# A change to a kernel

A Trainium2 kernel in raw Bass. Each change is traced through the code before it is run; then its result is given, and at the end why.

## The inputs

From the reference program:

~~~python
D_MODEL = 1024
BATCH = 1
SEQ = 512
DEPTH = 2
N_EVEN = (DEPTH + 1) // 2
N_ODD = DEPTH // 2
D_FF = 2816
POOL_WINDOWS = (2, 4, 8, 16)
POOL_GROUPS = len(POOL_WINDOWS)
POOL_DIM = D_MODEL // 2
POOL_GROUP_DIM = POOL_DIM // POOL_GROUPS
MLA_HEADS = 8
QK_NOPE_DIM = D_MODEL // 16
QK_ROPE_DIM = D_MODEL // 32
QK_HEAD_DIM = QK_NOPE_DIM + QK_ROPE_DIM
V_HEAD_DIM = D_MODEL // 16
Q_LORA_RANK = 3 * D_MODEL // 8
KV_LORA_RANK = D_MODEL // 4
ROPE_THETA = 10000.0
Q_BLOCK = 128
MIX_IN_EVEN = POOL_DIM + Q_LORA_RANK + KV_LORA_RANK + QK_ROPE_DIM
MIX_OUT_EVEN = POOL_DIM + MLA_HEADS * V_HEAD_DIM
CONV_DIM = D_MODEL
CONV_WIDTH = 3
NORM_EPS = 1e-6
DEPTH_2 = 1
MIX_WIDTH = D_MODEL
FNET_WIDTH = MIX_WIDTH // 2
FNET_GROUPS = 4
FNET_GROUP_DIM = FNET_WIDTH // FNET_GROUPS
HEAD_DIM = 64
N_Q_HEADS = (MIX_WIDTH - FNET_WIDTH) // HEAD_DIM
N_KV_HEADS = 2
GQA_GROUP = N_Q_HEADS // N_KV_HEADS
ATTN_WIDTH = N_Q_HEADS * HEAD_DIM
KV_WIDTH = N_KV_HEADS * HEAD_DIM
GRID_W = 64
def setup_inputs(seed=0):
    out = dict(first_inputs(seed))
    for name, value in second_inputs(seed + 1).items():
        if name != "x":
            out[name + "_2"] = value
    return out
def setup_inputs(seed=0):
    import zlib
    import numpy as np
    out = dict(_drawn_inputs(seed))
    spreads = {}
    factors = {'a_q_a_norm': 8.0,
     'a_kv_a_norm': 5.697,
     'a_q_head_norm': 8.0,
     'a_k_head_norm': 8.0,
     'ffn1_norm_2': 4.35,
     'mix_norm_2': 3.957,
     'fnet_b_2': 29.45,
     'q_norm_2': 8.0,
     'k_norm_2': 8.0,
     'ffn2_norm_2': 4.732}
    for name, (base, spread) in spreads.items():
        noise = np.random.default_rng([zlib.crc32(name.encode()), seed]).standard_normal(out[name].shape)
        drawn = base * np.exp(spread * noise) if base else spread * noise
        out[name] = __import__('jax').numpy.asarray(drawn.astype(out[name].dtype))
    for name, factor in factors.items():
        out[name] = (out[name] * factor).astype(out[name].dtype)
    return out
~~~

## The kernel

This version passes the check below. Parts that the changes do not touch are left out, as marked.

~~~python
import math
from contextlib import ExitStack
import numpy as np
import concourse.bass as bass
from concourse import mybir
from concourse.alu_op_type import AluOpType as ALU
F = mybir.dt.float32
R = mybir.dt.float32r
ACT = mybir.ActivationFunctionType
AX = mybir.AxisListType.X
T = 512
D = 1024
KT = D // 128
EPS = 1e-6
CAP = 1024
N_RAW = 3
N_SPLIT = 3
AHEAD = 2
OUTS = {True: ((2, "after"), (5, "after")), False: ((2, "after"), (5, "after"))}
PUT = {True: 5, False: 5}
SCALE_ACT = {True: (1, 3), False: (1, 3)}
LOOK = {True: 8, False: 6}
FILL = {True: 0, False: 0}
FADD = {True: 2, False: 2}
PMORE = 3
SCALE_POOL = {True: (0, 1, 2, 3), False: (0, 1, 2)}
EARLY = {True: 2, False: 0}
COLS = {}
_at = 0
for _name, _n in (
    ("ffn1_0", 8), ("mix_0", 8), ("ffn2_0", 8), ("ffn1_1", 8), ("mix_1", 8), ("ffn2_1", 8),
    ("ffn1_2", 8), ("mix_2", 8), ("ffn2_2", 8), ("final", 8), ("qa", 3), ("kva", 2),
    ("pscale", 4), ("conv", 24), ("fb", 4), ("kqcol", 2), ("gq", 96), ("gk", 96), ("gq2", 64), ("gk2", 64),
    ("cos", 128), ("sin", 128), ("cos2", 256), ("sin2", 256), ("ident", 128), ("mask", 128), ("inv", 64),
):
    COLS[_name] = (_at, _at + _n)
    _at += _n
NCOLS = _at
class Queue:
    def __init__(self, sem):
        self.sem, self.count, self.items = sem, 0, []
    def __call__(self, fn, *waits, inc=True):
        self.items.append((fn, [w for w in flat(waits)], inc))
        if not inc:
            return None
        self.count += 1
        return (self.sem, self.count)
    def play(self, eng):
        seen = {}
        for fn, waits, inc in self.items:
            for sem, value in waits:
                if seen.get(id(sem), 0) < value:
                    eng.wait_ge(sem, value)
                    seen[id(sem)] = value
            ins = fn(eng)
            if inc is True:
                ins.then_inc(self.sem, 1)
def flat(waits):
    for w in waits:
        if w is None:
            continue
        if isinstance(w, list):
            yield from flat(w)
        else:
            yield w
class Ring:
    def __init__(self, items, first=()):
        self.items, self.next = items, 0
        self.tokens = [list(first) for _ in items]
        self.held = [False] * len(items)
        self.freed = [0] * len(items)
    def take(self):
        assert not all(self.held), "no buffer whose last user is named"
        i = min((n for n in range(len(self.items)) if not self.held[n]), key=lambda n: self.freed[n])
        self.held[i] = True
        waits, self.tokens[i] = self.tokens[i], []
        return i, self.items[i], waits
    def free(self, i, *tokens):
        self.held[i] = False
        self.next += 1
        self.freed[i] = self.next
        self.tokens[i] += list(tokens)
def build(nc, a, out):
    with ExitStack() as ctx:
        def sb(name, shape, dt, scope=ctx):
            return scope.enter_context(nc.sbuf_tensor(name, shape, dt))
        def sem(name):
            return ctx.enter_context(nc.semaphore(name))
# ... lines 89 to 93 left out
        X = sb("X", [128, KT, T], F)
        Xh = sb("Xh", [128, KT, T], R)
        Xl = sb("Xl", [128, KT, T], R)
# ... lines 97 to 108 left out
        acc = Ring([sb(f"acc{i}", [128, T], F) for i in range(2)])
# ... lines 110 to 112 left out
        banks = Ring([ctx.enter_context(nc.psum_tensor(f"bank{i}", [128, 512], F)) for i in range(8)])
        def col(name, i=0, n=1):
            c = COLS[name][0] + i
            return par[:, c:c + n]
        ident = col("ident", 0, 128)
        t_par, t_gain = (s_par, 16), (s_gain, 16)
        sp(lambda e: e.dma_start(gain0[:, :], a["par"][:, 0:KT]).then_inc(s_gain, 16), inc=False)
        def load_x(t):
            sp(lambda e: e.dma_start(X[:, t, :], a["xT"][t * 128:(t + 1) * 128, :]).then_inc(s_x[t], 16), inc=False)
        def load_par():
            sp(lambda e: e.dma_start(par[:, :], a["par"]).then_inc(s_par, 16), inc=False)
        t_ones = pool(lambda e: e.memset(ones[:, :], 1.0))
        t_half = pool(lambda e: e.memset(half[:, :], -0.5))
        def chunks(w, k0, k1, n0, n1, per=None):
            n = n1 - n0
            per = per or min(4, CAP // n)
            got = []
            for k in range(k0, k1, per * 128):
                top = min(k1, k + per * 128)
                full = (top - k) // 128
                parts = []
                if full:
                    parts.append((128, 0, full, w[k:k + full * 128, n0:n1].rearrange("(k p) n -> p k n", p=128)))
                if rest := (top - k) % 128:
                    src = w[k + full * 128:top, n0:n1].rearrange("(k p) n -> p k n", k=1)
                    parts.append((rest, full, 1, src))
                got.append((parts, n, full + (rest > 0)))
            return got
        def chunks_ffn(wg, wu, wd):
            f, got = wg.shape[1], []
            for n0 in range(0, f, 256):
                n1 = min(f, n0 + 256)
                got += chunks(wg, 0, D, n0, n1, 4) + chunks(wu, 0, D, n0, n1, 4)
            for n0 in range(0, D, 256):
                got += chunks(wd, 0, f, n0, n0 + 256)
            return got
        stream = []
        stream += chunks_ffn(a["ffn1_w_gate"][0], a["ffn1_w_up"][0], a["ffn1_w_down"][0])
        wi = a["a_w_in"][0]
        for n0, n1 in ((0, 256), (256, 512), (896, 1024), (1024, 1184), (512, 768), (768, 896)):
            stream += chunks(wi, 0, D, n0, n1, 8 if n1 - n0 == 128 else 4)
        stream += chunks(a["a_w_pool"][0].rearrange("g c d -> (g c) d"), 0, 512, 0, 128)
        for n0 in (0, 512):
            stream += chunks(a["a_w_kv_up"][0], 0, 256, n0, n0 + 512)
        stream += chunks(a["a_w_q_up"][0], 0, 384, 0, 288)
        for n0 in range(0, 128 * EARLY[True], 256):
            stream += chunks(a["a_w_out"][0], 0, 512, n0, n0 + 256)
        for n0, n1 in ((288, 576), (576, 768)):
# ... lines 161 to 164 left out
        for w in ("ffn2", "ffn1"):
            l = 0 if w == "ffn2" else 1
            stream += chunks_ffn(a[w + "_w_gate"][l], a[w + "_w_up"][l], a[w + "_w_down"][l])
        for m in range(KT):
            for part in (1, 2, 0):
                n0 = part * D + m * 128
                stream += chunks(a["c_w_in"][0], 0, D, n0, n0 + 128, 8)
        for n0 in range(0, D, 256):
            stream += chunks(a["c_w_out"][0], 0, D, n0, n0 + 256)
        stream += chunks_ffn(a["ffn2_w_gate"][1], a["ffn2_w_up"][1], a["ffn2_w_down"][1])
        stream += chunks_ffn(a["ffn1_w_gate_2"], a["ffn1_w_up_2"], a["ffn1_w_down_2"])
        for n0 in (1024, 512, 768, 0, 256):
            stream += chunks(a["w_in_2"], 0, D, n0, n0 + 256, 4)
        stream += chunks(a["dft_c"], 0, 128, 0, 256)
        stream += chunks(a["dft_cs"], 0, T, 0, T)
        stream += chunks(a["dft_ss"], 0, T, 0, T)
        stream += chunks(a["fnet_w_2"].rearrange("g c d -> (g c) d"), 0, 512, 0, 128)
        for k0 in (0, 512):
# ... lines 183 to 190 left out
        def fetch():
            n = pos["dma"]
            if n >= len(stream):
                return
            pos["dma"] += 1
            r = n % N_RAW
            parts, width, _ = stream[n]
            waits, raw_used[r] = raw_used[r], []
            for rows, k0, nk, src in parts:
                dst = raw[r][0:rows, k0 * width:(k0 + nk) * width].rearrange("p (k n) -> p k n", n=width)
                sp(lambda e, dst=dst, src=src, r=r: e.dma_start(dst, src).then_inc(s_raw[r], 16), waits, inc=False)
                raw_fill[r] += 16
            landed[n] = (s_raw[r], raw_fill[r])
# ... lines 204 to 222 left out
        def use_chunk():
            n = pos["use"]
            pos["use"] += 1
            while pos["split"] <= min(n + AHEAD, len(stream) - 1):
                split()
            _, width, nk = stream[n]
            s = n % N_SPLIT
            h = wh[s][:, :].rearrange("p (k n) -> p k n", n=width) if CAP % width == 0 else \
                wh[s][:, 0:nk * width].rearrange("p (k n) -> p k n", n=width)
            l = wl[s][:, :].rearrange("p (k n) -> p k n", n=width) if CAP % width == 0 else \
                wl[s][:, 0:nk * width].rearrange("p (k n) -> p k n", n=width)
            return h, l, nk, ready.pop(n)
        def chunk_done(token):
            split_used[(pos["use"] - 1) % N_SPLIT].append(token)
        def mm3(o, lh, ll, rh, rl, start, stop, *waits, inc=False, skip=False):
            pe(lambda e: e.matmul(o, ll, rh, start=start, stop=False, skip_group_check=skip), *waits, inc=False)
            pe(lambda e: e.matmul(o, lh, rl, start=False, stop=False, skip_group_check=skip), inc=False)
            return pe(lambda e: e.matmul(o, lh, rh, start=False, stop=stop, skip_group_check=skip), inc=inc)
        xs = {"tok": [None] * KT, "acc": None, "gain": None}
        x_split = [None] * KT
        x_used = []
        def square_into(src, n, cell, *waits):
            p = src.shape[0]
            if n == 0:
                i, buf, w = acc.take()
                tok = act(lambda e: e.activation(buf[0:p, :], src, ACT.Square), *waits, w)
                return (i, buf, tok)
            i, buf, prev = cell
            j, s, w = sq.take()
            t1 = act(lambda e: e.activation(s[0:p, :], src, ACT.Square), *waits, w)
            t2 = dve(lambda e: e.tensor_tensor(buf[:, :], buf[:, :], s[:, :], ALU.add), t1, prev)
            sq.free(j, t2)
            return (i, buf, t2)
        def x_ready(t, tok, gain):
            xs["tok"][t] = tok
            if gain is not None:
                g = col(gain, t)
                th = act(lambda e: e.activation(Xh[:, t, :], X[:, t, :], ACT.Copy, scale=g), tok, x_used, t_par)
                tl = dve(lambda e: e.scalar_tensor_tensor(Xl[:, t, :], X[:, t, :], g, Xh[:, t, :].bitcast(F),
                                                          ALU.mult, ALU.subtract), th, tok, x_used, t_par)
                x_split[t] = [th, tl]
            xs["acc"] = square_into(X[:, t, :], t, xs["acc"], tok)
        def token_stats(cells, n):
            b, bank, w = banks.take()
            got = []
            for c, (i, buf, tok) in enumerate(cells):
                for t in range(4):
                    tp = pe(lambda e, c=c, t=t, buf=buf: e.matmul(
                        bank[:, 4 * c + t:4 * c + t + 1], buf[:, t * 128:(t + 1) * 128], ones[:, 0:1],
                        start=True, stop=True), w, tok, t_ones)
                acc.free(i, tp)
            for c in range(len(cells)):
                k, v, wv = small.take()
                t1 = dve(lambda e, c=c, v=v: e.tensor_scalar(v[:, 0:4], bank[:, 4 * c:4 * c + 4], 1.0 / n[c], EPS,
                                                             ALU.mult, ALU.add), tp, wv)
                banks.free(b, t1)
                m, r4, wr = r4s.take()
                t2 = pool(lambda e, v=v, r4=r4: e.tensor_tensor(r4[:, :], v[:, 0:4], half[:, 0:4], ALU.pow),
                          t1, t_half, wr)
                small.free(k, t2)
                got.append((m, r4, t2))
            return got
        norm = {}
        def stats_a():
            [(m, r4, tok)] = token_stats([xs["acc"]], [D])
            i, dg, w = diag.take()
            tt = [dve(lambda e, t=t: e.tensor_scalar(dg[:, t * 128:(t + 1) * 128], ident, r4[:, t:t + 1], None,
                                                     ALU.mult), tok, w, t_par) for t in range(4)]
            norm["a"] = (i, dg, tt)
            norm["r4"] = (m, r4, tok, tt)
        def stats_b():
            i, dg, tt = norm["a"]
            b, bank, w = banks.take()
            tp = pe(lambda e: e.matmul(bank[:, :], ones[:, :], dg[:, :], start=True, stop=True), w, tt, t_ones)
            diag.free(i, tp)
            j, r, wr = rb.take()
            tr = act(lambda e: e.activation(r[:, :], bank[:, :], ACT.Copy), tp, wr)
            banks.free(b, tr)
            norm["rb"] = (j, r, tr)
            norm["uses"] = []
        def end_norm():
            rb.free(norm["rb"][0], *norm["uses"])
            m, _, _, tt = norm["r4"]
            r4s.free(m, *tt, *norm["uses"])
            norm.clear()
        def proj(widths, kt, hook=None, hi=None, lo=None, dep=None, tail=128):
            hi, lo, dep = hi or Xh, lo or Xl, dep or (lambda k: x_split[k])
            held = [banks.take() for _ in widths]
            k, toks = 0, []
            first = True
            while k < kt:
                h, l, nk, tok = use_chunk()
                for kk in range(nk):
                    p = tail if k + kk == kt - 1 else 128
                    for m, wd in enumerate(widths):
                        b, bank, w = held[m]
                        sl = slice(m * 128, m * 128 + wd)
                        last = k + kk == kt - 1
                        tp = mm3(bank[0:wd, :], h[0:p, kk, sl], l[0:p, kk, sl], hi[0:p, k + kk, :], lo[0:p, k + kk, :],
                                 first, last, w, tok, dep(k + kk), inc=last or (kk == nk - 1 and m == len(widths) - 1))
                        if last:
                            toks.append(tp)
                    first = False
                chunk_done(tp)
                k += nk
                if hook:
                    hook()
            return [(b, bank, tp) for (b, bank, _), tp in zip(held, toks)], tp
        def hooks(*fns):
            left = list(fns)
            def go():
                if left:
                    f = left.pop(0)
                    if f:
                        f()
            return go
        def residual(hi, lo, kt, dep, factor, gain, tail=128):
            tp = None
            for mp in range(4):
                got, tp = proj([128, 128], kt, hi=hi, lo=lo, dep=dep, tail=tail)
                for m, (b, bank, tok) in enumerate(got):
                    t = 2 * mp + m
                    tx = dve(lambda e, bank=bank, t=t: e.scalar_tensor_tensor(
                        X[:, t, :], bank[:, :], factor, X[:, t, :], ALU.mult, ALU.add), tok, xs["tok"][t], xs["busy"][t])
                    banks.free(b, tx)
                    x_ready_late(t, tx, gain)
            return tp
        xs["busy"] = [[] for _ in range(KT)]
        def x_ready_late(t, tok, gain):
            na, nd = act.count, dve.count
            x_ready(t, tok, gain)
            xs["busy"][t] = [(act.sem, act.count), (dve.sem, dve.count)]
            assert act.count > na and dve.count >= nd
        def fence():
            return [(q.sem, q.count) for q in (pe, act, dve, pool) if q.count]
        def ffn(f, gain_next):
            nt = -(-f // 128)
            tail = f - (nt - 1) * 128
            with ExitStack() as scope:
# ... lines 362 to 396 left out
                residual(Hh, Hl, nt, lambda k: hdep[k], 0.5, gain_next, tail)
        def split_tile(hi, lo, src, scale, *waits, func=None):
            th = act(lambda e: e.activation(hi, src, ACT.Copy, scale=scale), *waits)
            tl = dve(lambda e: e.scalar_tensor_tensor(lo, src, scale, hi.bitcast(F), ALU.mult, ALU.subtract),
                     th, *waits)
            return [th, tl]
        def split_plain(hi, lo, src, *waits):
            th = act(lambda e: e.activation(hi, src, ACT.Copy), *waits)
            tl = dve(lambda e: e.tensor_tensor(lo, src, hi.bitcast(F), ALU.subtract), th, *waits)
            return [th, tl]
        def bc(ap, axis, shape):
            return ap.unsqueeze(axis).to_broadcast(shape)
        def load_exp():
            act(lambda e: e.activation(spare[:, :], ones[:, 0:1], ACT.Exp), t_ones)
        def attention(heads, causal, PT, Pr, mx, sc, nb, L, Li, cc, ccdep, old, prep=None, fill=iter(())):
            PTh, PTl = PT
            pt_free = [list(old) for _ in range(2)]
# ... lines 414 to 431 left out
            def exponentials(h, i, b, bank, n, t1):
                c = 4 * h + i
                s1, ts = sc(i, h)
                t2 = dve(lambda e: e.tensor_scalar(nb[:, c:c + 1], mx[:, c:c + 1], s1, None, ALU.mult), t1, ts, old)
                j, P, wp = Pr.take()
                t3 = act(lambda e: e.activation(P[:, 0:n], bank[:, 0:n], ACT.Exp, bias=nb[:, c:c + 1], scale=s1,
                                                accum_out=L[:, c:c + 1]), t2, ts, wp, old)
                banks.free(b, t3)
                state[h]["p"].append([j, P, n, t3])
            def invert(h, i):
                c = 4 * h + i
                t3 = state[h]["p"][i][3]
                state[h]["p"][i].append(dve(lambda e: e.reciprocal(Li[:, c:c + 1], L[:, c:c + 1]), t3, old))
            def normalise(h, i):
                p = state[h]["p"][i]
                _, P, n, t3, t4 = p
                c = 4 * h + i
                if i in SCALE_POOL[causal]:
                    p[3] = pool(lambda e: e.tensor_scalar(P[:, 0:n], P[:, 0:n], Li[:, c:c + 1], None, ALU.mult), t4, t3)
                elif i in SCALE_ACT[causal]:
                    p[3] = act(lambda e: e.activation(P[:, 0:n], P[:, 0:n], ACT.Copy, scale=Li[:, c:c + 1]), t4, t3)
                else:
                    p[3] = dve(lambda e: e.tensor_scalar(P[:, 0:n], P[:, 0:n], Li[:, c:c + 1], None, ALU.mult), t4, t3)
            def turn(h, i):
                j, P, n, tok = state[h]["p"][i][:4]
                b, bank, w = banks.take()
                for c in range(n // 128):
                    tp = pe(lambda e, c=c: e.transpose(bank[:, c * 128:(c + 1) * 128], P[:, c * 128:(c + 1) * 128],
                                                       ident), w, tok, t_par)
                Pr.free(j, tp)
                return b, bank, n, tp
            def turned_high(h, i, b, bank, n, tp):
                dh = PTh[:, 0:n // 128, i * 128:(i + 1) * 128]
                src = bank[:, 0:n].rearrange("p (c q) -> p c q", q=128)
                return act(lambda e: e.activation(dh, src, ACT.Copy), tp, pt_free[i // 2])
            def turned_low(h, i, b, bank, n, tp, th):
                dh = PTh[:, 0:n // 128, i * 128:(i + 1) * 128]
                dl = PTl[:, 0:n // 128, i * 128:(i + 1) * 128]
                src = bank[:, 0:n].rearrange("p (c q) -> p c q", q=128)
                tl = dve(lambda e: e.tensor_tensor(dl, src, dh.bitcast(F), ALU.subtract), th, tp, pt_free[i // 2])
                banks.free(b, th, tl)
                state[h]["pt"] += [th, tl]
            def out(h, part):
# ... lines 475 to 486 left out
                return b, bank, off, tp
            def put(h, b, bank, off, tp):
                rows = slice(off, off + 64)
                t = 4 + h // 2
                ts = split_plain(cc[0][rows, t, :], cc[1][rows, t, :], bank[rows, :], tp, x_used)
                banks.free(b, *ts)
                ccdep[t] += ts
            n, ahead = 4 * len(heads), LOOK[causal]
            def start(k):
                s = scores(*divmod(k, 4)) if k < n else None
                next(fill, None)
                if causal and k in (1, 2) and k <= EARLY[True]:
                    first_half_add(k - 1)
                if 0 <= k - 1 < n:
                    invert(*divmod(k - 1, 4))
                if s:
                    exponentials(*divmod(k, 4), *s)
                next(fill, None)
                if 0 <= k - 1 < n:
                    normalise(*divmod(k - 1, 4))
            def prepare(k):
                if prep and k % 4 < 2 and k < n:
                    prep(k // 4, k % 4)
# ... lines 510 to 541 left out
        def mixer_pool_mla(gain_next):
            with ExitStack() as scope:
                old = fence()
                def s(name, shape, dt):
                    return sb("a_" + name, shape, dt, scope)
                RB = s("RB", [128, 10, T], R)
                QT = Ring([s(f"QT{i}", [128, 2, T], R) for i in range(2)], old)
# ... lines 549 to 588 left out
                def latent(n, b, bank, tok):
                    _, r, tr = norm["rb"]
                    i, z, w = zf.take()
                    t1 = dve(lambda e: e.tensor_tensor(z[:, :], bank[:, :], r[:, :], ALU.mult), tok, tr, w)
                    banks.free(b, t1)
                    norm["uses"].append(t1)
                    g = col("qa", n) if n < 3 else col("kva", n - 3)
                    lat[n] = split_tile(lath[n], latl[n], z[:, :], g, t1, old, t_par)
                    c = int(n >= 3)
                    cells[c] = square_into(z[:, :], n if n < 3 else n - 3, cells[c], t1)
                    zf.free(i, *lat[n], (act.sem, act.count))
                pooled = [None] * 4
                def pool_in(g, b, bank, tok):
                    _, r, tr = norm["rb"]
                    t1 = dve(lambda e: e.tensor_tensor(ups[g][:, 16:528], bank[:, :], r[:, :], ALU.mult), tok, tr, old)
                    banks.free(b, t1)
                    norm["uses"].append(t1)
                    pooled[g] = t1
# ... lines 607 to 632 left out
                def pool_more(n=PMORE):
                    for _ in range(n):
                        next(steps, None)
                def token_major(c, t, kt, k0, h, l, w, tok, n):
                    b, bank, wb = banks.take()
                    for k in range(kt):
                        sl = slice(t * 128, t * 128 + 128)
                        tp = mm3(bank[:, 0:n], lath[k0 + k][:, sl], latl[k0 + k][:, sl], h[:, k, 0:n], l[:, k, 0:n],
                                 k == 0, k == kt - 1, wb, tok, lat[k0 + k], inc=k == kt - 1)
                    return b, bank, tp
# ... lines 643 to 676 left out
                def rotate(dst, src, tc, ts, shape, *waits):
# ... lines 678 to 680 left out
                    A, B = A[:, 0:n, :], B[:, 0:n, :]
                    u1 = dve(lambda e: e.tensor_tensor(A, src, tc, ALU.mult), *waits, wa)
                    u2 = dve(lambda e: e.tensor_tensor(B[:, :, 0:16], src[:, :, 16:32], ts[:, :, 0:16], ALU.mult),
                             *waits, wb)
                    u3 = dve(lambda e: e.tensor_tensor(B[:, :, 16:32], src[:, :, 0:16], ts[:, :, 16:32], ALU.mult),
                             *waits, wb)
                    u4 = dve(lambda e: e.tensor_tensor(dst, A, B, ALU.add), u1, u2, u3, *waits)
                    ra.free(i, u4)
                    rbb.free(j, u4)
# ... lines 690 to 704 left out
                def finish_keys(c, t):
                    hs = slice(4 * c, 4 * c + 4)
                    x1 = dve(lambda e: e.tensor_tensor(ktm[:, t, hs, 0:64], ktm[:, t, hs, 0:64],
                                                       bc(rk[:, t, hs], 2, [128, 4, 64]), ALU.mult), kdep[c], rk_ready[c])
                    x2 = dve(lambda e: e.tensor_tensor(ktm[:, t, hs, 64:96], bc(krr[:, t, :], 1, [128, 4, 32]),
                                                       bc(rk[:, t, hs], 2, [128, 4, 32]), ALU.mult),
                             t_krr, rk_ready[c], old)
                    kfin[c] += [x1, x2]
# ... lines 713 to 789 left out
                def scale(i, h):
                    if h not in t_sc:
                        hs, nh, y4 = t_rq[h]
                        ts = dve(lambda e: e.tensor_tensor(sc[:, :, hs], rq[:, :, hs],
                                                           bc(r1q[:, :], 2, [128, 4, nh]), ALU.mult), y4, y5, old)
                        for head in range(hs.start, hs.stop):
                            t_sc[head] = ts
                    return sc[:, i, h:h + 1], t_sc[h]
# ... lines 798 to 800 left out
                for t in range(EARLY[True]):
                    first_half_product(t, ccdep)
                def later():
                    yield from queries(3, 3)
                    for t in range(4):
                        finish_keys(1, t)
                    yield from queries(6, 2)
# ... lines 808 to 813 left out
                def head(h):
                    return lambda: made[h]
                def prep(h, which):
# ... lines 817 to 832 left out
                    def done(tok):
                        QT.free(iq, tok)
                        KTr.free(i, tok)
                    def V(j):
                        vs = slice(128 * (h // 2), 128 * (h // 2) + 128)
                        return Vh[:, j, vs], Vl[:, j, vs], vdep[j]
                    made[h] = (qh, ql, hi, lo, V, 64 * (h % 2), [tq_, ts], done)
                attention([head(h) for h in range(8)], True, (RB[:, 0:4, :], RB[:, 4:8, :]), Pr, mx,
                          scale, nb, L, Li, (Xh, Xl), ccdep, old, prep, later())
                dep = lambda k: ccdep[k]
                mixer_out(dep, gain_next)
        def mixer_out(dep, gain_next):
            toks, last = [], None
            for mp in range(4):
                got, last = proj([128, 128], 4, hi=Xh[:, 4:8, :], lo=Xl[:, 4:8, :], dep=lambda k: dep(4 + k))
                for m, (b, bank, tok) in enumerate(got):
                    t = 2 * mp + m
                    tx = add_to_x(t, b, bank, tok)
                    toks.append(tx)
                    xs["acc"] = square_into(X[:, t, :], t, xs["acc"], tx)
            x_used[:] = [last]
            for t in range(KT):
                g = col(gain_next, t)
                x_split[t] = split_tile(Xh[:, t, :], Xl[:, t, :], X[:, t, :], g, toks[t], x_used, t_par)
                xs["busy"][t] = [(act.sem, act.count), (dve.sem, dve.count)]
        def add_to_x(t, b, bank, tok):
            tx = dve(lambda e: e.tensor_tensor(X[:, t, :], bank[:, :], X[:, t, :], ALU.add),
                     tok, xs["tok"][t], xs["busy"][t])
            banks.free(b, tx)
            xs["tok"][t] = tx
            return tx
        early = {}
        def first_half_product(t, ccdep):
            if t % 2 == 0:
                early["w"] = use_chunk()
            h, l, _, tok = early["w"]
            b, bank, w = banks.take()
            sl = slice(128 * (t % 2), 128 * (t % 2) + 128)
            for k in range(4):
                tp = mm3(bank[:, :], h[:, k, sl], l[:, k, sl], Xh[:, k, :], Xl[:, k, :], k == 0, k == 3, w, tok,
                         ccdep[k], inc=k == 3)
            if t % 2:
                chunk_done(tp)
            early[t] = (b, bank, tp)
        def first_half_add(t):
            add_to_x(t, *early.pop(t))
        def mixer_conv(gain_next):
            with ExitStack() as scope:
                old = fence()
                Yh = sb("c_Yh", [128, KT, T], R, scope)
                Yl = sb("c_Yl", [128, KT, T], R, scope)
                ub = Ring([sb(f"c_u{i}", [128, T + 2], F, scope) for i in range(2)], old)
                yb = Ring([sb(f"c_y{i}", [128, T], F, scope) for i in range(2)], old)
                gbb = Ring([sb(f"c_g{i}", [128, T], F, scope) for i in range(2)], old)
                hb = Ring([sb(f"c_h{i}", [128, T], F, scope) for i in range(2)], old)
                tz = [pool(lambda e, b=b: e.memset(b[:, 0:2], 0.0), old) for b in ub.items]
                ydep = [None] * KT
                hook = hooks(stats_a, stats_b)
                for m in range(KT):
                    gc, _ = proj([128], KT, hook=hook)
                    hh, _ = proj([128], KT, hook=hook)
                    gb, last = proj([128], KT)
                    (bc_, pc, tc), (bh, ph, th), (bg, pg, tg) = gc[0], hh[0], gb[0]
                    _, r, tr = norm["rb"]
                    i, U, w = ub.take()
                    j, H, w2 = hb.take()
                    t1 = dve(lambda e, U=U, pc=pc: e.tensor_tensor(U[:, 2:], pc[:, :], r[:, :], ALU.mult), tc, tr, w)
                    banks.free(bc_, t1)
                    t2 = dve(lambda e, H=H, ph=ph: e.tensor_tensor(H[:, :], ph[:, :], r[:, :], ALU.mult), th, tr, w2)
                    banks.free(bh, t2)
                    t3 = dve(lambda e, U=U, H=H: e.tensor_tensor(U[:, 2:], U[:, 2:], H[:, :], ALU.mult), t1, t2)
                    hb.free(j, t3)
                    k, Y, w = yb.take()
                    q, G, w3 = gbb.take()
                    c0, c1, c2 = (col("conv", 8 * n + m) for n in range(3))
                    t4 = dve(lambda e, Y=Y, U=U, c0=c0: e.tensor_scalar(Y[:, :], U[:, 0:T], c0, None, ALU.mult),
                             t3, w, tz, t_par)
                    t5 = dve(lambda e, Y=Y, U=U, c1=c1: e.scalar_tensor_tensor(Y[:, :], U[:, 1:T + 1], c1, Y[:, :],
                                                                              ALU.mult, ALU.add), t4)
                    t6 = dve(lambda e, Y=Y, U=U, c2=c2: e.scalar_tensor_tensor(Y[:, :], U[:, 2:T + 2], c2, Y[:, :],
                                                                              ALU.mult, ALU.add), t5)
                    ub.free(i, t6)
                    t7 = dve(lambda e, G=G, pg=pg: e.tensor_tensor(G[:, :], pg[:, :], r[:, :], ALU.mult), tg, tr, w3)
                    banks.free(bg, t7)
                    norm["uses"].append(t7)
                    t8 = dve(lambda e, G=G, Y=Y: e.tensor_tensor(Y[:, :], G[:, :], Y[:, :], ALU.mult), t6, t7)
                    gbb.free(q, t8)
                    ydep[m] = split_plain(Yh[:, m, :], Yl[:, m, :], Y[:, :], t8, old)
                    yb.free(k, *ydep[m])
                end_norm()
                x_used[:] = [last]
                residual(Yh, Yl, KT, lambda k: ydep[k], 1.0, gain_next)
        def mixer_fnet_gqa(gain_next):
            with ExitStack() as scope:
                old = fence()
                def s(name, shape, dt):
                    return sb("g_" + name, shape, dt, scope)
                RB = s("RB", [128, 8, T], R)
# ... lines 931 to 955 left out
                def rotate(dst, src, tc, ts, n, *waits):
                    i, A, wa = ra.take()
                    j, B, wb = rbb.take()
                    A = A[:, 0:n * 64].rearrange("p (h c) -> p h c", c=64)
                    B = B[:, 0:n * 64].rearrange("p (h c) -> p h c", c=64)
                    u1 = dve(lambda e: e.tensor_tensor(A, src, tc, ALU.mult), *waits, wa)
                    us = []
                    for o in (0, 16, 32, 48):
                        p = o ^ 16
                        us.append(dve(lambda e, o=o, p=p: e.tensor_tensor(
                            B[:, :, o:o + 16], src[:, :, p:p + 16], ts[:, :, o:o + 16], ALU.mult), *waits, wb))
                    u4 = dve(lambda e: e.tensor_tensor(dst, A, B, ALU.add), u1, *us, *waits)
                    ra.free(i, u4)
                    rbb.free(j, u4)
                    return us[-1], u4
                vdep, qdep, kdep = [[] for _ in range(4)], [], []
                hook = hooks(None, stats_a, stats_b)
                for blk in range(3):
# ... lines 974 to 1026 left out
                    if blk == 0:
                        w1 = dve(lambda e: e.tensor_scalar(vk[:, :, :], ssk[:, :, :], 1.0 / 64, EPS, ALU.mult, ALU.add),
                                 *kdep, old)
                        w2 = pool(lambda e: e.tensor_tensor(rk[:, :, :], vk[:, :, :], half[:, 0:8].rearrange(
                            "p (a b) -> p a b", a=4), ALU.pow), w1, t_half, old)
                        w3 = dve(lambda e: e.tensor_tensor(rk[:, :, :], rk[:, :, :], bc(r4[:, :], 2, [128, 4, 2]),
                                                           ALU.mult), w2, tr4)
                        kfin = []
                        for d in range(2):
                            for t in range(4):
                                kfin.append(dve(lambda e, t=t, d=d: e.tensor_tensor(
                                    ktm[:, t, :, d, :], krr[:, t], bc(rk[:, t, :], 2, [128, 2, 64]), ALU.mult),
                                    w3, kdep, old))
                y1 = dve(lambda e: e.tensor_tensor(r2[:, :], r4[:, :], r4[:, :], ALU.mult), tr4, old)
                y2 = dve(lambda e: e.tensor_tensor(vq[:, :, :], ssq[:, :, :], bc(r2[:, :], 2, [128, 4, 8]), ALU.mult),
                         y1, qdep, old)
                y3 = dve(lambda e: e.tensor_scalar(vq[:, :, :], vq[:, :, :], 1.0 / 64, EPS, ALU.mult, ALU.add), y2)
                y4 = pool(lambda e: e.tensor_tensor(rq[:, :, :], vq[:, :, :], half[:, :].rearrange(
                    "p (a b) -> p a b", a=4), ALU.pow), y3, t_half, old)
                y5 = dve(lambda e: e.tensor_scalar(r8[:, :], r4[:, :], 0.125, None, ALU.mult), tr4, old)
                t_sc = []
                def scale(i, h):
                    if not t_sc:
                        t_sc.append(dve(lambda e: e.tensor_tensor(sc[:, :, :], rq[:, :, :],
                                                                  bc(r8[:, :], 2, [128, 4, 8]), ALU.mult), y4, y5, old))
                    return sc[:, i, h:h + 1], t_sc[0]
                udep = [None] * 4
                for n in range(2):
                    got, last = proj([128, 128], KT)
                    _, r, tr = norm["rb"]
                    for m, (b, bank, tok) in enumerate(got):
                        g = 2 * n + m
                        i, z, w = Pr.take()
                        t1 = dve(lambda e, z=z, bank=bank: e.tensor_tensor(z[:, :], bank[:, :], r[:, :], ALU.mult),
                                 tok, tr, w)
                        banks.free(b, t1)
                        norm["uses"].append(t1)
                        udep[g] = split_plain(RB[:, g, :], RB[:, 4 + g, :], z[:, :], t1, old)
                        Pr.free(i, *udep[g])
                norm["uses"] += [y1, y5, t_sc, kfin[-1], w3, *vdep[0], *vdep[1], *vdep[2], *vdep[3]]
                end_norm()
                x_used[:] = [last]
                h, l, _, tok = use_chunk()
                abdep = [[[] for _ in range(4)] for _ in range(4)]
                for g in range(4):
                    for t2 in range(2):
# ... lines 1073 to 1098 left out
                mdep = []
                for g in range(4):
                    b, bank, _ = held[g]
                    ts = split_plain(RB[:, g, :], RB[:, 4 + g, :], bank[:, :], toks[g], rb_used)
                    banks.free(b, *ts)
                    mdep.append(ts)
                qt_dep, kt_dep = [], []
                for p in range(2):
                    b, bank, w = banks.take()
                    for t in range(4):
                        tp = pe(lambda e, t=t, p=p, bank=bank: e.transpose(
                            bank[:, t * 128:(t + 1) * 128], ktm[:, t, p].rearrange("p a b -> p (a b)"), ident),
                            w, kfin, t_par)
                    ts = split_plain(KTs[:, 0, p, :], KTs[:, 1, p, :], bank[:, :], tp, old)
                    banks.free(b, *ts)
                    kt_dep.append(ts)
                for p in range(4):
                    b, bank, w = banks.take()
                    for t in range(4):
                        tp = pe(lambda e, t=t, p=p, bank=bank: e.transpose(
                            bank[:, t * 128:(t + 1) * 128],
                            qtm[:, t, 2 * p:2 * p + 2, :].rearrange("p a b -> p (a b)"), ident), w, qdep, t_par)
                    ts = split_plain(QTs[:, 0, p, :], QTs[:, 1, p, :], bank[:, :], tp, toks)
                    banks.free(b, *ts)
                    qt_dep.append(ts)
# ... lines 1124 to 1137 left out
                def head(h):
                    def make():
                        p, off, kv = h // 2, 64 * (h % 2), h // 4
                        rows = slice(off, off + 64)
                        def V(j):
                            return (V2h[:, j, kv].rearrange("p a b -> p (a b)"),
                                    V2l[:, j, kv].rearrange("p a b -> p (a b)"), vdep[j])
                        return (QTs[rows, 0, p, :], QTs[rows, 1, p, :], KTs[rows, 0, kv, :], KTs[rows, 1, kv, :], V,
                                off, [qt_dep[p], kt_dep[kv]], lambda tok: None)
                    return make
                attention([head(h) for h in range(8)], False, (RB[:, 0:4, :], RB[:, 4:8, :]), Pr, mx,
                          scale, nb, L, Li, (Xh, Xl), ccdep,
                          old + [(pe.sem, pe.count)])
                mixer_out(lambda k: ccdep[k], gain_next)
        load_x(0)
        fetch()
        load_x(1)
        load_x(2)
        load_x(3)
# ... lines 1157 to 1169 left out
            xs["busy"][t] = [(act.sem, act.count), (dve.sem, dve.count)]
# ... lines 1171 to 1182 left out
        stats_b()
        _, r, tr = norm["rb"]
        with ExitStack() as scope:
            old = fence()
            fin = [sb(f"fin{t}", [128, T], F, scope) for t in range(KT)]
            for t in range(KT):
                tf = dve(lambda e, t=t: e.scalar_tensor_tensor(fin[t][:, :], X[:, t, :], col("final", t), r[:, :],
                                                               ALU.mult, ALU.mult), tr, xs["tok"][t], t_par, old)
                sp(lambda e, t=t: e.dma_start(out[t * 128:(t + 1) * 128, :], fin[t][:, :]).then_inc(s_out, 16),
                   tf, inc=False)
        assert pos["use"] == len(stream), (pos, len(stream))
        block = ctx.enter_context(nc.Block())
        @block.sync
        def _(e):
            sp.play(e)
            e.wait_ge(s_out, 16 * KT)
        @block.tensor
        def _(e):
            pe.play(e)
        @block.scalar
        def _(e):
            act.play(e)
        @block.vector
        def _(e):
            dve.play(e)
        @block.gpsimd
        def _(e):
            pool.play(e)
# ... lines 1211 to 1213 left out
    def angles(p, dim):
        inv = f(10000.0) ** (-np.arange(0, dim, 2, dtype=f) / f(dim))
        ang = (p[:, None] * inv[None, :]).astype(f)
        return np.cos(ang), np.sin(ang)
    def tiles(x):
        return x.reshape(4, 128, -1).transpose(1, 0, 2).reshape(128, -1)
# ... lines 1220 to 1228 left out
    def dft(n):
        a = 2 * np.pi * ((np.arange(n)[:, None] * np.arange(n)[None, :]) % n) / n
        return np.cos(a), np.sin(a)
# ... lines 1232 to 1236 left out
_WEIGHTS = ["ffn1_w_gate", "ffn1_w_up", "ffn1_w_down", "ffn2_w_gate", "ffn2_w_up", "ffn2_w_down", "a_w_in", "a_w_q_up",
            "a_w_kv_up", "a_w_pool", "a_w_out", "c_w_in", "c_w_out", "ffn1_w_gate_2", "ffn1_w_up_2", "ffn1_w_down_2",
            "w_in_2", "fnet_w_2", "w_out_2", "ffn2_w_gate_2", "ffn2_w_up_2", "ffn2_w_down_2"]
def kernel(**inputs):
# ... lines 1241 to 1244 left out
    def cols(v):
        return v.reshape(-1, 128).T
    def rows(v):
        return np.broadcast_to(v.reshape(1, -1), (128, v.size))
# ... lines 1249 to 1270 left out
    for name, v in arrays.items():
        v = np.ascontiguousarray(v)
        feed[f"in_{name}"] = v
        a[name] = nc.dram_tensor(f"in_{name}", v.shape, mybir.dt.from_np(v.dtype), kind="ExternalInput").ap()
    out = nc.dram_tensor("out_0", (D, T), F, kind="ExternalOutput").ap()
# ... lines 1276 to 1279 left out
~~~

## The check

Each version is built for the chip and then run in the instruction-level simulator with its race detector on. The run must end, and the outputs must be finite and agree with the reference within bounds. A version can fail by a data race, a semaphore race, a deadlock, NaN or inf, wrong values, a read of memory that it has not written, or a refusal by the build. The simulator fills memory that was never written with NaN and refuses most reads of bytes that still belong to an earlier tile.

## Change 1, to the kernel above

~~~diff
--- before.py
+++ after.py
@@ -23,8 +23,10 @@
 FILL = {True: 0, False: 0}
 FADD = {True: 2, False: 2}
 PMORE = 3
+RADD, KADD = 1, 1
 SCALE_POOL = {True: (0, 1, 2, 3), False: (0, 1, 2)}
 EARLY = {True: 2, False: 0}
+DOWN = ((0, 2, 4), (2, 4, 4), (4, 6, 4), (6, 7, 8), (7, 8, 8))
 COLS = {}
 _at = 0
 for _name, _n in (
@@ -138,14 +140,14 @@
                     parts.append((rest, full, 1, src))
                 got.append((parts, n, full + (rest > 0)))
             return got
+        def chunks_down(w, f):
+            return [c for n0, n1, per in DOWN for c in chunks(w, 0, f, 128 * n0, 128 * n1, per)]
         def chunks_ffn(wg, wu, wd):
             f, got = wg.shape[1], []
             for n0 in range(0, f, 256):
                 n1 = min(f, n0 + 256)
                 got += chunks(wg, 0, D, n0, n1, 4) + chunks(wu, 0, D, n0, n1, 4)
-            for n0 in range(0, D, 256):
-                got += chunks(wd, 0, f, n0, n0 + 256)
-            return got
+            return got + chunks_down(wd, f)
         stream = []
         stream += chunks_ffn(a["ffn1_w_gate"][0], a["ffn1_w_up"][0], a["ffn1_w_down"][0])
         wi = a["a_w_in"][0]
@@ -169,8 +171,7 @@
             for part in (1, 2, 0):
                 n0 = part * D + m * 128
                 stream += chunks(a["c_w_in"][0], 0, D, n0, n0 + 128, 8)
-        for n0 in range(0, D, 256):
-            stream += chunks(a["c_w_out"][0], 0, D, n0, n0 + 256)
+        stream += chunks_down(a["c_w_out"][0], D)
         stream += chunks_ffn(a["ffn2_w_gate"][1], a["ffn2_w_up"][1], a["ffn2_w_down"][1])
         stream += chunks_ffn(a["ffn1_w_gate_2"], a["ffn1_w_up_2"], a["ffn1_w_down_2"])
         for n0 in (1024, 512, 768, 0, 256):
@@ -286,8 +287,9 @@
         def stats_a():
             [(m, r4, tok)] = token_stats([xs["acc"]], [D])
             i, dg, w = diag.take()
-            tt = [dve(lambda e, t=t: e.tensor_scalar(dg[:, t * 128:(t + 1) * 128], ident, r4[:, t:t + 1], None,
-                                                     ALU.mult), tok, w, t_par) for t in range(4)]
+            tt = [dve(lambda e: e.tensor_tensor(dg[:, :].rearrange("p (t q) -> p t q", t=4),
+                                                bc(ident, 1, [128, 4, 128]), bc(r4[:, :], 2, [128, 4, 128]), ALU.mult),
+                      tok, w, t_par)]
             norm["a"] = (i, dg, tt)
             norm["r4"] = (m, r4, tok, tt)
         def stats_b():
@@ -338,10 +340,9 @@
             return go
         def residual(hi, lo, kt, dep, factor, gain, tail=128):
             tp = None
-            for mp in range(4):
-                got, tp = proj([128, 128], kt, hi=hi, lo=lo, dep=dep, tail=tail)
-                for m, (b, bank, tok) in enumerate(got):
-                    t = 2 * mp + m
+            for t0, t1, _ in DOWN:
+                got, tp = proj([128] * (t1 - t0), kt, hi=hi, lo=lo, dep=dep, tail=tail)
+                for t, (b, bank, tok) in enumerate(got, t0):
                     tx = dve(lambda e, bank=bank, t=t: e.scalar_tensor_tensor(
                         X[:, t, :], bank[:, :], factor, X[:, t, :], ALU.mult, ALU.add), tok, xs["tok"][t], xs["busy"][t])
                     banks.free(b, tx)
@@ -960,11 +961,12 @@
                     B = B[:, 0:n * 64].rearrange("p (h c) -> p h c", c=64)
                     u1 = dve(lambda e: e.tensor_tensor(A, src, tc, ALU.mult), *waits, wa)
                     us = []
-                    for o in (0, 16, 32, 48):
-                        p = o ^ 16
+                    B4, s4, t4 = (v.rearrange("p h (r c) -> p h r c", r=2) for v in (B, src, ts))
+                    for o, p in ((0, 16), (16, 0)):
                         us.append(dve(lambda e, o=o, p=p: e.tensor_tensor(
-                            B[:, :, o:o + 16], src[:, :, p:p + 16], ts[:, :, o:o + 16], ALU.mult), *waits, wb))
-                    u4 = dve(lambda e: e.tensor_tensor(dst, A, B, ALU.add), u1, *us, *waits)
+                            B4[:, :, :, o:o + 16], s4[:, :, :, p:p + 16], t4[:, :, :, o:o + 16], ALU.mult), *waits, wb))
+                    add = (dve, pool)[RADD]
+                    u4 = add(lambda e: e.tensor_tensor(dst, A, B, ALU.add), u1, *us, *waits)
                     ra.free(i, u4)
                     rbb.free(j, u4)
                     return us[-1], u4
@@ -1034,7 +1036,7 @@
                         kfin = []
                         for d in range(2):
                             for t in range(4):
-                                kfin.append(dve(lambda e, t=t, d=d: e.tensor_tensor(
+                                kfin.append((dve, pool)[KADD](lambda e, t=t, d=d: e.tensor_tensor(
                                     ktm[:, t, :, d, :], krr[:, t], bc(rk[:, t, :], 2, [128, 2, 64]), ALU.mult),
                                     w3, kdep, old))
                 y1 = dve(lambda e: e.tensor_tensor(r2[:, :], r4[:, :], r4[:, :], ALU.mult), tr4, old)
@@ -1063,7 +1065,7 @@
                         norm["uses"].append(t1)
                         udep[g] = split_plain(RB[:, g, :], RB[:, 4 + g, :], z[:, :], t1, old)
                         Pr.free(i, *udep[g])
-                norm["uses"] += [y1, y5, t_sc, kfin[-1], w3, *vdep[0], *vdep[1], *vdep[2], *vdep[3]]
+                norm["uses"] += [y1, y5, kfin[-1], w3, *vdep[0], *vdep[1], *vdep[2], *vdep[3]]
                 end_norm()
                 x_used[:] = [last]
                 h, l, _, tok = use_chunk()
@@ -1102,7 +1104,7 @@
                     ts = split_plain(RB[:, g, :], RB[:, 4 + g, :], bank[:, :], toks[g], rb_used)
                     banks.free(b, *ts)
                     mdep.append(ts)
-                qt_dep, kt_dep = [], []
+                qt_dep, kt_dep, kt_used = [], [], []
                 for p in range(2):
                     b, bank, w = banks.take()
                     for t in range(4):
@@ -1112,6 +1114,7 @@
                     ts = split_plain(KTs[:, 0, p, :], KTs[:, 1, p, :], bank[:, :], tp, old)
                     banks.free(b, *ts)
                     kt_dep.append(ts)
+                    kt_used.append(tp)
                 for p in range(4):
                     b, bank, w = banks.take()
                     for t in range(4):
@@ -1145,6 +1148,12 @@
                         return (QTs[rows, 0, p, :], QTs[rows, 1, p, :], KTs[rows, 0, kv, :], KTs[rows, 1, kv, :], V,
                                 off, [qt_dep[p], kt_dep[kv]], lambda tok: None)
                     return make
+                Pr = Ring(Pr.items + [ktm[:, t:t + 2, :, :, :].rearrange("p t a b c -> p (t a b c)") for t in (0, 2)]
+                          + [tabs[:, n:n + 2, :, :].rearrange("p n t c -> p (n t c)") for n in (0, 2)], [t for ts in Pr.tokens for t in ts])
+                for i in range(6, 8):
+                    Pr.free(i, *kt_used)
+                for i in range(8, 10):
+                    Pr.free(i, *flat([qdep, kdep]))
                 attention([head(h) for h in range(8)], False, (RB[:, 0:4, :], RB[:, 4:8, :]), Pr, mx,
                           scale, nb, L, Li, (Xh, Xl), ccdep,
                           old + [(pe.sem, pe.count)])
@@ -1186,7 +1195,8 @@
             old = fence()
             fin = [sb(f"fin{t}", [128, T], F, scope) for t in range(KT)]
             for t in range(KT):
-                tf = dve(lambda e, t=t: e.scalar_tensor_tensor(fin[t][:, :], X[:, t, :], col("final", t), r[:, :],
+                put = pool if t in (2, 5) else dve
+                tf = put(lambda e, t=t: e.scalar_tensor_tensor(fin[t][:, :], X[:, t, :], col("final", t), r[:, :],
                                                                ALU.mult, ALU.mult), tr, xs["tok"][t], t_par, old)
                 sp(lambda e, t=t: e.dma_start(out[t * 128:(t + 1) * 128, :], fin[t][:, :]).then_inc(s_out, 16),
                    tf, inc=False)
~~~

### Trace

**Step 1. Hunks in order.**
- New constants RADD, KADD and DOWN.
- `chunks_down` replaces the four 256-wide loops for the down weights and `c_w_out`. This touches `stream`, the raw and split slots, and `s_raw`.
- `stats_a`: four `tensor_scalar` become one broadcast `tensor_tensor` into `dg`.
- `residual` walks DOWN, which changes widths and banks.
- fnet `rotate`: four half products become two 4-D ones, and the sum moves to pool.
- `kfin` moves to pool.
- `t_sc` leaves `norm["uses"]`.
- `kt_used` is added, and `Pr` is rebuilt with two `ktm` halves and two `tabs` halves.
- Final scaling of tiles 2 and 5 goes to pool.

**Step 2. Does the stream still match its use?** For f = 2816 there are 22 k-tiles. DOWN (0,2,4) gives columns 0:256 in chunks of 4, so five chunks of 4 and one of 2. (6,7,8) gives columns 768:896 in chunks of 8, 8 and 6. `residual` calls `proj([128] * (t1 - t0), 22)`: first trip two banks, k = 0, 4, 8, 12, 16, 20, with the last nk = 2 ending at 22. The fourth trip has one bank and k = 0, 8, 16, with nk = 6 ending at 22. `c_w_out` has kt 8: two chunks for a pair, one for a single. 8 × 128 = 1024 = CAP, the shape `c_w_in` already has. Both `stream` and `residual` read the same DOWN, so `pos["use"] == len(stream)` holds over these entries. `split` is left out; no new width reaches it.

**Step 3. Increments in the one-bank projection.** `inc=last or (kk == nk - 1 and m == len(widths) - 1)` with m = 0 and len 1 increments at each chunk end, so `chunk_done(tp)` always gets a token. `enumerate(got, t0)` gives t = 0,1 / 2,3 / 4,5 / 6 / 7, each once. `square_into` sees n == 0 first. Both lambda values are bound by default arguments. The single-bank groups occupy whole banks from the Ring, so no group shares a bank.

**Step 4. `stats_a`.** Output [128,4,128]. `ident` [128,128] gets axis 1, and `r4` [128,4] gets axis 2. Element (p,t,q) is ident[p,q]·r4[p,t], the same as before. It waits `tok` (pool's pow), `w` and `t_par`. `tt` is still a list; `stats_b` waits it and `end_norm` unpacks it with `*tt`. Closed.

**Step 5. `rotate` indices.** With r=2, c=32: o=0, p=16 writes columns 0:16 and 32:48 from 16:32 and 48:64. o=16, p=0 writes 16:32 and 48:64 from 0:16 and 32:48. The old `p = o ^ 16` pairs were 0↔16 and 32↔48, hence equal. Are three free dims legal? The Trainium skill's DVE page on scalar operands calls the layout "three 3-D patterns", and its SBUF page gives the partition count a separate field; [h, 2, 16] is three free dims. A broadcast over h adds only a zero step. It fits.

**Step 6. Sum on pool.** A and B come from the `ra` and `rbb` rings and are written by vector into SBUF. Could pool read them early? `u1, *us, *waits` are waited. Reuse: `ra.free(i, u4)` and `rbb.free(j, u4)` carry the pool token, and the next `u1` and `us` wait `wa` and `wb`. `dst` must be SBUF: its readers include PE transposes of `qtm`, so it is. `us[-1]` still follows u1 and the first half product in vector's count, so it covers the readers of `src`. The callers in 974 to 1026 are left out, so how they collect tokens is not seen. The printed readers wait `kdep` and `qdep`, which likely already named the sum.

**Step 7. `kfin` on pool.** It waits `w3, kdep, old`. w3 is vector's rewrite of `rk`; `krr` comes under kdep. All operands are SBUF and partition-aligned. The GPSIMD page warns that consecutive Pool instructions are no barrier between cores, but each core reads its own partitions here and kdep's semaphore is also waited. The `ktm` transposes wait all of `kfin`. Pool order: w2 needs w1 (vector), which needs kdep, whose sums stand earlier on pool. The program appends in dependency order, so no cycle.

**Step 8. Is `t_sc` needed in `uses`?** At that line the list is empty, as `scale` is called only in attention. Its instruction reads `rq` and `r8`, not `r4`; y5, which reads r4, remains. Removal loses no protection.

**Step 9. New `Pr` slots on `ktm`.** `ktm[:, t:t+2]` has 2·2·2·64 = 512 elements, as `P[:, 0:n]` with n = 512 needs. The last reads are the PE transposes for p = 0 and 1, with t = 0 to 3 inside each. `kt_used` holds each p's last `tp`. A PE token counts completion, and the TensorE page states that matmuls complete in program order, so `tp` covers the three before it. Writers `kfin` were awaited by those transposes. `t3` waits `wp`, which holds both tokens.

**Step 10. New slots on `tabs`.** `n:n+2` gives 2·4·64 = 512. Readers are u1 and `us`. Each pool sum waits both, and the sums are in qdep and kdep, so `flat([qdep, kdep])` orders the Exp write behind every table read. Queries (blk 1, 2) end before this point. Any table read in lines 1124 to 1137 is not seen.

**Step 11. Ring arithmetic.** Indices 6 to 9 assume six old items; the declaration is left out. The old tokens are flattened onto every slot, so `z` users from `udep` are covered. Freed stamps 1 to 4 make slots 0 to 5 go first. Slices of an AP serve `P[:, c*128:...]` like a tensor. After attention, `fence()` includes every queue's count, so later scopes wait for these writes.

**Step 12. Final on pool.** `put` is bound in `build`, while attention's `put` is its own local. Operands X, `par` and `r` are SBUF. `xs["tok"]`, `tr` and `t_par` are waited, and the output DMA waits `tf`. Whether pool takes `scalar_tensor_tensor` is not stated by the Trainium skill; this is the remaining legality doubt. No evidence against it was found.

**Step 13. Weighing.** No fault follows from the printed lines. The riskiest new access is the Exp write into `tabs` and `ktm`, closed by `Pr.free(i, *flat([qdep, kdep]))` and `Pr.free(i, *kt_used)`. The residual risks are the pool `scalar_tensor_tensor` and the unseen callers of `rotate`. The forecast is that the check should be met.

Verdict before the run: it passes the check (chance of passing: 84 in 100).

### Result

The version was refused by the build.

~~~text
ValueError: I-23545: Engine Pool is invalid for TensorScalarPtr instruction. Must be DVE. A scalar_tensor_tensor runs only on the Vector engine (DVE), and the compiler refuses the program. Use nc.vector.scalar_tensor_tensor
  line 1218, in build: @block.gpsimd
  line 1220, in _: pool.play(e)
  line 57, in play: ins = fn(eng)
  line 1199, in <lambda>: tf = put(lambda e, t=t: e.scalar_tensor_tensor(fin[t][:, :], X[:, t, :], col("final", t), r[:, :],
~~~

## Trying a fix

The build refuses a `scalar_tensor_tensor` queued on Pool: line 1199 is the final scaling, reached through `pool.play(e)` at line 1220 and `fn(eng)` at line 57. The change's `put = pool if t in (2, 5) else dve` put it there; the old line always used `dve`. Step 12 named the legality doubt but weighed it too lightly. Tile 2 raises it first and tile 5 would follow. The other printed uses of this instruction are on `dve`, and the sums and `kfin` moved to pool are `tensor_tensor`. A repair that keeps both tiles on pool must form (X·final)·r from instructions that Pool takes. `normalise` already queues `tensor_scalar` with a column scalar on pool, and `rotate` `tensor_tensor`. Splitting the product keeps both tiles on pool; returning them to `dve` would drop that part of the change.

~~~diff
--- before.py
+++ after.py
@@ -1196,7 +1196,11 @@
             fin = [sb(f"fin{t}", [128, T], F, scope) for t in range(KT)]
             for t in range(KT):
-                put = pool if t in (2, 5) else dve
-                tf = put(lambda e, t=t: e.scalar_tensor_tensor(fin[t][:, :], X[:, t, :], col("final", t), r[:, :],
-                                                               ALU.mult, ALU.mult), tr, xs["tok"][t], t_par, old)
+                if t in (2, 5):
+                    tg = pool(lambda e, t=t: e.tensor_scalar(fin[t][:, :], X[:, t, :], col("final", t), None, ALU.mult),
+                              xs["tok"][t], t_par, old)
+                    tf = pool(lambda e, t=t: e.tensor_tensor(fin[t][:, :], fin[t][:, :], r[:, :], ALU.mult), tg, tr)
+                else:
+                    tf = dve(lambda e, t=t: e.scalar_tensor_tensor(fin[t][:, :], X[:, t, :], col("final", t), r[:, :],
+                                                                   ALU.mult, ALU.mult), tr, xs["tok"][t], t_par, old)
                 sp(lambda e, t=t: e.dma_start(out[t * 128:(t + 1) * 128, :], fin[t][:, :]).then_inc(s_out, 16),
                    tf, inc=False)
~~~

Both Pool instructions are forms that earlier pool items already use, and the order of the two products is kept. The second waits `tg` before it reads `fin[t]`, and the output DMA waits the second's token. No buffer is added. The refused item stood near the end of the last queue played, so earlier items had been emitted. The simulator has not yet judged the new `Pr` slots or the moved sums; their printed waits look complete. Chance of passing: 88 in 100.

The patched version passed the check.

The run confirms the cause: with the product split, the build accepts the version and the check passes. The patch cures the fault. Tiles 2 and 5 stay on pool, so no part of the change is dropped. What it gives up is the single instruction: each of these tiles now takes two Pool instructions, the second waiting for the first. The patched version was not run on a chip.

## Why change 1 failed

The deciding rule comes from the message itself: `scalar_tensor_tensor` belongs to the Vector engine alone, so data, shapes and waits play no part. Before the change, the engine choice protected these lines: every final tile was issued through `dve`. The lambda names no engine, so moving it to the `pool` queue changed which engine received the operation.

On a chip. The build refuses this version, so no program exists and nothing reaches a chip.

The trace in hindsight. Step 12 went wrong. It found the right line and named "Whether pool takes `scalar_tensor_tensor`" as the remaining legality doubt, then let it go with "No evidence against it was found". The printed kernel gave a warning before the run: every printed `scalar_tensor_tensor` went through `dve`, while the printed `pool` items were only `memset`, `tensor_tensor` and `tensor_scalar`. The changed line was thus the first printed use of that operation on that engine. It should have weighed more in step 13, which ranked the `Pr` writes above it.

Step 1 miscounts: `chunks_down` replaces two loops over `range(0, D, 256)`, each of four passes, not four loops. This had no part in the refusal.

To carry over. When a change moves an instruction to another engine, check that this exact operation is accepted there, separately from its operands and waits. For `scalar_tensor_tensor` the message settles it: the build takes it on Vector alone. For another operation, a first appearance on a new engine is a reason to check, not proof of a refusal.
